# A change to a kernel

A Trainium2 kernel in raw Bass. Each change is traced through the code before it is run; then its result is given, and at the end why.

## The inputs

From the reference program:

~~~python
D_MODEL = 1024
BATCH = 1
SEQ = 512
DEPTH = 2
N_MIXERS = 2
N_A_LAYERS = (DEPTH + 1) // 2
N_B_LAYERS = DEPTH // 2
DIL_CONFIGS = ((128, 1), (512, 4), (2048, 16))
N_GROUPS = len(DIL_CONFIGS)
A_HEADS = 8
A_HEAD_DIM = 128
A_WIDTH = A_HEADS * A_HEAD_DIM
A_QKV_COLS = 3 * N_GROUPS * A_WIDTH
B_HEADS = 8
Q_LORA = 256
KV_LORA = 128
NOPE_DIM = 128
ROPE_DIM = 64
V_DIM = 128
QK_DIM = NOPE_DIM + ROPE_DIM
B_IN_COLS = Q_LORA + KV_LORA + ROPE_DIM
D_FF = 4 * D_MODEL
ROPE_THETA = 10000.0
EPS = 1e-6
Q_BLOCK = 128
NEG_FILL = -1e30
DEPTH_2 = 1
D_MIX = D_MODEL
D_ATTN = D_MIX // 2
D_LRU = D_MIX - D_ATTN
HEAD_DIM = 64
V_DIM_2 = 2 * HEAD_DIM
N_ATTN_HEADS = D_ATTN // V_DIM_2
N_LRU_BLOCKS = 8
LRU_BLOCK = D_LRU // N_LRU_BLOCKS
CONV_WIDTH = 4
CONV_PAD = (CONV_WIDTH // 2, CONV_WIDTH - 1 - CONV_WIDTH // 2)
LRU_C = 8.0
MIX_IN = 3 * D_ATTN + 2 * D_LRU
D_FF_2 = ((8 * D_MODEL // 3 + 127) // 128) * 128
N_SUB = 3
_first_inputs = second_inputs
def setup_inputs(seed=0):
    out = dict(first_inputs(seed))
    for name, value in second_inputs(seed + 1).items():
        if name != "x":
            out[name + "_2"] = value
    return out
def setup_inputs(seed=0):
    import zlib
    import numpy as np
    out = dict(_drawn_inputs(seed))
    spreads = {}
    factors = {'norm_mix': 3.663,
     'a_q_gain': 8.0,
     'a_k_gain': 8.0,
     'b_q_a_gain': 8.0,
     'b_kv_a_gain': 4.324,
     'b_q_gain': 8.0,
     'b_k_gain': 8.0,
     'b_ada_2': 4.08,
     'norm_g_2': 4.033,
     'lru_lambda_2': 25.167,
     'conv_w_2': 5.209,
     'conv_b_2': 8.0,
     'lru_w_gate_2': 5.924,
     'lru_b_gate_2': 8.0}
    for name, (base, spread) in spreads.items():
        noise = np.random.default_rng([zlib.crc32(name.encode()), seed]).standard_normal(out[name].shape)
        drawn = base * np.exp(spread * noise) if base else spread * noise
        out[name] = __import__('jax').numpy.asarray(drawn.astype(out[name].dtype))
    for name, factor in factors.items():
        out[name] = (out[name] * factor).astype(out[name].dtype)
    return out
~~~

## The kernel

This version passes the check below. Parts that the changes do not touch are left out, as marked.

~~~python
from contextlib import ExitStack
import numpy as np
import concourse.bass as bass
from concourse import mybir
F32 = mybir.dt.float32
F32R = mybir.dt.float32r
I32 = mybir.dt.int32
ALU = mybir.AluOpType
ACT = mybir.ActivationFunctionType
AX = mybir.AxisListType
P = 128
T = 512
RES = 4
D = 1024
KT = D // P
UNIT = KT * P
EPS = 1e-6
HEADS = 8
GROUPS = 3
A_SCALE = 128.0 ** -0.5
B_SCALE = 192.0 ** -0.5
C_SCALE = 64.0 ** -0.5
FFN_CHUNKS = 4
HID = 22
HALF = HID // 2
ADA_COLS = 9 * D // 8
LAMBDA_INIT = 0.2
NEG = -1e30
A_UNITS = HEADS * 9
U_A = 0
U_AO = U_A + A_UNITS
U_F0 = U_AO + KT
U_BIN = U_F0 + FFN_CHUNKS * 16
U_BQ = U_BIN + 4
U_BK = U_BQ + 3
U_BV = U_BK + 1
U_BO = U_BV + 1
U_F1 = U_BO + KT
U_S1 = U_F1 + FFN_CHUNKS * 16
U_MI = U_S1 + 2 * 3 * HALF
U_MO = U_MI + 20
U_S2 = U_MO + KT
UNITS = U_S2 + 2 * 3 * HALF
PRE_V = 16
R2 = U_AO
R3 = U_S1
def slot(u):
    if u < R2:
        return u % 3
    if u < R3:
        return (u - R2) % 4
    return ((R3 - R2) % 4 + (u - R3) % 3) % 4
def slot_use(u):
    return sum(slot(v) == slot(u) for v in range(u))
COLS = {}
def _cols():
    n = 0
    for name, width in (("norm_mix", 16), ("norm_ffn", 16), ("a_q_gain", 3), ("a_k_gain", 3),
                        ("b_q_a_gain", 2), ("b_kv_a_gain", 1), ("b_q_gain", 2), ("b_k_gain", 2),
                        ("c", 8), ("b_ada", 72), ("norm_g", 48), ("subln", 1), ("conv_w", 16),
                        ("conv_b", 4), ("gate_b", 16), ("lru_lambda", 8), ("freq", 1), ("eps", 1),
                        ("one", 1), ("halfpi", 1)):
        COLS[name] = (n, width)
        n += width
    return n
N_COLS = _cols()
def build(nc, stream, x_in, cols_in, lam_in, pos_in, ada_in, gate_in, rope_in, consts_in, mask_in, out, stop="all"):
    with ExitStack() as ctx:
        base = [(nc.sbuf_base + 31) // 32 * 32]
        def at(name, shape, off, dt=F32):
            return nc.alloc_sbuf_tensor_at(name, shape, dt, offset=off)
        def fixed(name, shape, dt=F32):
            t = at(name, shape, base[0], dt)
            n = 4
            for s in shape[1:]:
                n *= s
            base[0] += (n + 31) // 32 * 32
            return t
        x = fixed("x", [P, KT, T])
        h_hi = fixed("h_hi", [P, KT, T], F32R)
        h_lo_off = base[0]
        h_lo = fixed("h_lo", [P, KT, T], F32R)
        raw = fixed("raw", [P, 4, UNIT])
        w_hi = fixed("w_hi", [P, 4, UNIT], F32R)
        w_lo = fixed("w_lo", [P, 4, UNIT], F32R)
        sq = fixed("sq", [P, 2, T])
        nrm = fixed("nrm", [P, 2, T])
        rst = fixed("rst", [P, 2, T])
        ones = fixed("ones", [P, P])
        ident = fixed("ident", [P, P])
        rotm = fixed("rotm", [P, P])
        cols = fixed("cols", [P, N_COLS])
        ada = fixed("ada", [P, 72])
        csilu = fixed("csilu", [P, 8])
        small = fixed("small", [P, 64])
        arena = base[0]
        KB = 1024
        a_oh = at("a_oh", [P, HEADS, T], arena, F32R)
        a_ol = at("a_ol", [P, HEADS, T], arena + 16 * KB, F32R)
        a_qk = at("a_qk", [P, 2, 6, T], arena + 32 * KB)
        a_mask = at("a_mask", [P, RES, 768], arena + 56 * KB)
        a_cos = at("a_cos", [P, T], arena + 68 * KB)
        a_sin = at("a_sin", [P, T], arena + 70 * KB)
        a_raw = at("a_raw", [P, 2, T], arena + 72 * KB)
        a_t3 = at("a_t3", [P, T], arena + 76 * KB)
        a_s = at("a_s", [P, 2, 768], arena + 78 * KB)
        a_pt = at("a_pt", [P, 768], arena + 84 * KB)
        a_v = at("a_v", [P, GROUPS, T], arena + 87 * KB)
        f_hi = at("f_hi", [P, KT, T], arena, F32R)
        f_lo = at("f_lo", [P, KT, T], arena + 16 * KB, F32R)
# ... lines 111 to 130 left out
        b_sin = at("b_sin", [P, T], arena + 90 * KB)
        b_tmp = at("b_tmp", [P, T], arena + 92 * KB)
        b_half = at("b_half", [P, 2, P], arena + 94 * KB)
        y = at("y", [P, KT, T], arena)
        s_hi = at("s_hi", [P, HALF, T], arena + 16 * KB, F32R)
        s_lo = at("s_lo", [P, HALF, T], arena + 38 * KB, F32R)
        s_g = at("s_g", [P, 2, T], arena + 60 * KB)
        s_s = at("s_s", [P, 2, T], arena + 64 * KB)
        s_t = at("s_t", [P, T], arena + 68 * KB)
        c_cos = at("c_cos", [P, T], arena + 92 * KB)
        c_sin = at("c_sin", [P, T], arena + 94 * KB)
        c_ang = at("c_ang", [P, T], arena + 70 * KB)
        c_k = at("c_k", [P, T], arena + 72 * KB)
        c_red = at("c_red", [P, 2, T], arena + 74 * KB)
        c_pos = at("c_pos", [P, T], arena + 78 * KB, I32)
        m_qk = at("m_qk", [P, 8, T], arena)
        m_v = at("m_v", [P, 4, T], arena + 16 * KB)
        m_gl = at("m_gl", [P, 4, T], arena + 24 * KB)
        m_xc = at("m_xc", [P, 4, T], arena + 32 * KB)
        m_a = at("m_a", [P, 4, T], arena + 40 * KB)
        m_m = at("m_m", [P, 4, T], arena + 48 * KB)
        m_b = at("m_b", [P, 4, T], arena + 56 * KB)
        m_xr = at("m_xr", [P, 4, T + 4], arena + 64 * KB)
        m_h = at("m_h", [P, 4, T], arena + 64 * KB)
        m_p = at("m_p", [P, 2, T], arena + 73 * KB)
        m_w = at("m_w", [P, 2, T], arena + 77 * KB)
        m_wt = at("m_wt", [P, 2, T], arena + 81 * KB)
        m_tmp = at("m_tmp", [P, 2, T], arena + 85 * KB)
        gatew = at("gatew", [P, 16, P], arena + 73 * KB)
        assert arena + 96 * KB <= nc.sbuf_usable_end, (arena, nc.sbuf_usable_end)
        psum = ctx.enter_context(nc.psum_tensor("psum", [P, 8, 512], F32))
        def bank(b, n=512, o=0):
            return psum[:, b, o:o + n]
        S = {}
        names = ("gz mm lo hi raw0 raw1 raw2 raw3 x_in par_in tab_in msk_in pre_a pre_v pre_p btab gw_in cpos_in out_st "
                 "A_evac A_sq A_ms A_ln A_rst A_qn A_rt A_rope A_vt A_V A_S A_sm A_nmx A_exp A_rd A_p A_T A_pta A_ptd "
                 "A_PV A_oH A_oL ada0 ada1 ada2 ada3 AD ADm ADc adp "
                 "BI_ev BI_sq BI_ms BI_ln BI_rst BI_s BI_hi BI_lo B_out B_ea B_ed B_sqr B_tmp B_rot B_t B_kr "
                 "P_sq P_ms P_km P_ln P_rst P_op B_S B_mx B_nmx B_exp B_rd B_pn B_T B_pt B_PV B_oH B_oL "
                 "tb_v tb_a tb_x mz M_cv M_hs M_ev M_rot M_c M_qk M_vt M_V M_xc M_g M_sig M_tanh M_exp M_a2 M_m2 M_sqrt M_bx M_h "
                 "M_th M_gl M_rec M_rh M_rl C_S C_mx C_nmx C_exp C_rd C_w C_w2 C_T C_pt C_PV C_o C_sq C_ms C_ln C_rst C_s C_hi C_lo")
        for n in names.split():
            S[n] = ctx.enter_context(nc.semaphore(n))
        for n in ("F_r F_s F_hi F_lo F_x Sw_g Sw_s Sw_hi Sw_lo Sw_out Sw_y R_x MO_y N_sq N_ms N_ln N_rst N_s N_hi N_lo "
                  "Y_sq Y_ms Y_ln Y_rst Y_t Y_x").split():
            S[n] = ctx.enter_context(nc.semaphore(n))
        CREDIT = {"mm": 3, "lo": 3, "A_sm": 1, "A_T": 2, "A_PV": 1, "A_pta": 1, "A_ptd": 1, "A_oL": 1,
                  "AD": 4, "ADm": 1, "ADc": 1, "F_x": 4, "F_s": 2, "F_lo": 2, "B_oL": 1}
        def after(name, idx):
            v = idx + 1 + CREDIT.get(name, 0)
            return S[name], (max(v, 0) if isinstance(v, int) else v)
        def credits(eng, *which):
            for n in which:
                eng.sem_inc(S[n], CREDIT[n])
        def col(name, k=0):
            return cols[:, COLS[name][0] + k:COLS[name][0] + k + 1]
        def f32(t):
            return t.bitcast(F32)
        def tile_of(t, sl, w):
            return t[:, sl, w * P:(w + 1) * P]
        block = ctx.enter_context(nc.Block())
        def b_out(e):
            def ends_unit(f):
                return (f < 12 and f % 4 == 3) or f in (19, 27)
            if ends_unit(e):
                return after("mm", U_BQ + e // 4 if e < 12 else U_BK if e == 19 else U_BV)
            return after("B_out", sum(not ends_unit(f) for f in range(e)))
        def b_evacuated(e):
            return after("B_ea" if e % 2 == 0 else "B_ed", e // 2)
        def sw_out(ph, half, o):
            if o == KT - 1:
                return after("mm", (U_S1, U_S2)[ph] + 33 * half + 32)
            return after("Sw_out", (2 * ph + half) * (KT - 1) + o)
        @block.sync
        def _(sp):
            def load_unit(u, sl, use0):
                sp.wait_ge(*after("lo", u - 3))
                sp.dma_start(raw[:, sl, :], stream[bass.ds(u, 1)].rearrange("a p n -> (a p) n")) \
                  .then_inc(S[f"raw{sl}"], 16)
            def load_ada(c, sl):
                sp.wait_ge(*after("AD", c - 4))
                sp.dma_start(ada_raw[:, sl, :], ada_in[bass.ds(c, 1)].rearrange("a p n -> (a p) n")) \
                  .then_inc(S[f"ada{sl}"], 16)
            sp.dma_start(x[:], x_in).then_inc(S["x_in"], 16)
            sp.dma_start(cols[:], cols_in).then_inc(S["par_in"], 16)
            sp.dma_start(ones[:], consts_in[0]).then_inc(S["tab_in"], 16)
            for u in range(3):
# ... lines 218 to 229 left out
            def ffn_loads(layer):
                with sp.Fori(0, FFN_CHUNKS) as i:
                    for j in range(16):
                        load_unit((U_F0, U_F1)[layer] + i * 16 + j, slot((U_F0, U_F1)[layer] + j), 0)
                        if 2 <= j < 10:
                            load_ada((4 * layer + i) * 8 + j - 2, (j - 2) % 4)
            ffn_loads(0)
            for u in range(U_BIN, U_F1):
                load_unit(u, slot(u), 0)
                if u == U_BIN + 3:
                    sp.wait_ge(*after("F_x", 31))
                    sp.dma_start(b_cos[:], rope_in[2]).then_inc(S["btab"], 16)
                    sp.dma_start(b_sin[:], rope_in[3]).then_inc(S["btab"], 16)
# ... lines 243 to 251 left out
            for k in range(KT):
                sp.wait_ge(*after("Y_x", 16 + k))
                sp.dma_start(out[:, k, :], x[:, k, :]).then_inc(S["out_st"], 16)
            sp.wait_ge(S["out_st"], 16 * KT)
        @block.gpsimd
        def _(pool):
            credits(pool, "lo")
            def low(u, sl):
                pool.wait_ge(*after("hi", u))
                nc.gpsimd.tensor_tensor(w_lo[:, sl, :], raw[:, sl, :], f32(w_hi[:, sl, :]), ALU.subtract) \
                  .then_inc(S["lo"], 1)
# ... lines 263 to 278 left out
        def _(pe):
            credits(pe, "mm", "A_T", "A_PV", "ADm")
            def mm3(o, whi, wlo, xh, xl, start, stop):
                nc.tensor.matmul(o, whi, xh, start=start, stop=False)
                nc.tensor.matmul(o, whi, xl, start=False, stop=False)
                return nc.tensor.matmul(o, wlo, xh, start=False, stop=stop)
# ... lines 285 to 291 left out
            def square_sums(nn, k):
                pe.wait_ge(*after("N_sq", 8 * nn + k))
                nc.tensor.matmul(bank(7), ones[:], sq[:, k % 2, :], start=(k == 0), stop=(k == KT - 1)) \
                  .then_inc(S["N_ms"], 1)
            def y_square_sums(yy, k):
                pe.wait_ge(*after("Y_sq", 8 * yy + k))
                nc.tensor.matmul(bank(7), ones[:], sq[:, k % 2, :], start=(k == 0), stop=(k == KT - 1)) \
                  .then_inc(S["Y_ms"], 1)
            def norm_ready(nn):
                return lambda k: after("N_lo", 8 * nn + k)
            def rotate(src, o):
                return nc.tensor.matmul(o, rotm[:], src, start=True, stop=True)
            def transposes(src, o, n):
                for b in range(n):
                    last = nc.tensor.transpose(o[:, b * P:(b + 1) * P], src[:, b * P:(b + 1) * P], ident[:])
                return last
# ... lines 308 to 373 left out
            def ffn(layer, i, last):
                u0 = (U_F0, U_F1)[layer]
                c = 4 * layer + i
                for j in range(16):
                    if j < 4:
                        pe.wait_ge(*after("F_x", 8 * c + j - 4))
                    elif j < 12:
                        pe.wait_ge(*after("F_s", 8 * c + j - 4))
                    else:
                        pe.wait_ge(*after("F_x", 8 * c + j - 12))
                    sl = slot(u0 + j)
                    if j < 8:
                        unit(u0 + 16 * i + j, sl, bank(j % 4), h_hi, h_lo, norm_ready(1 + 2 * layer) if j == 0 else None)
                    else:
                        unit(u0 + 16 * i + j, sl, bank(j % 4), f_hi, f_lo,
                             (lambda k: after("F_lo", 8 * c + k)) if j == 8 else None)
                    if j == 10:
                        pe.wait_ge(*after("AD", 8 * c + 7))
                        pe.wait_ge(*after("ADc", c - 1))
                        for q in range(9):
                            m = nc.tensor.matmul(bank(6, 1, q), ada_acc[:, q * P:(q + 1) * P], ones[:, 0:1],
                                                 start=True, stop=True)
                        m.then_inc(S["ADm"], 1)
                    if last and j >= 10:
                        square_sums(2 + 2 * layer, j - 10) if layer == 0 else square_sums(4, j - 10)
                if last:
                    nn = 2 + 2 * layer
                    square_sums(nn, 6)
                    square_sums(nn, 7)
            def swiglu(ph, half):
                u0 = (U_S1, U_S2)[ph] + 33 * half
                c = 2 * ph + half
                for n in range(30):
                    e = n - 6
                    if e >= 22:
                        pe.wait_ge(*after("Sw_y", 8 * c + e - 22))
                    elif e >= 0:
                        pe.wait_ge(*after("Sw_s", HALF * c + e // 2))
                    elif c > 0:
                        pe.wait_ge(*after("Sw_y", 8 * c + e))
                    o = bank(n % 6)
                    if n < 22:
                        unit(u0 + n, slot(u0 + n), o, h_hi, h_lo, norm_ready((4, 6)[ph]) if n == 0 and half == 0 else None)
                        continue
                    d = n - 22
                    for k in range(HALF):
                        w = HALF * d + k
                        u = u0 + 22 + w // KT
                        if w % KT == 0:
                            pe.wait_ge(*after("lo", u))
                        if d == 0:
                            pe.wait_ge(*after("Sw_lo", HALF * c + k))
                        m = mm3(o, tile_of(w_hi, slot(u), w % KT), tile_of(w_lo, slot(u), w % KT),
                                s_hi[:, k, :], s_lo[:, k, :], k == 0, k == HALF - 1)
                        if w % KT == KT - 1:
                            m.then_inc(S["mm"], 1)
                    if d < KT - 1:
                        m.then_inc(S["Sw_out"], 1)
                    if half == 1 and d >= 2:
                        y_square_sums(2 * ph, d - 2)
                if half == 1:
                    y_square_sums(2 * ph, 6)
                    y_square_sums(2 * ph, 7)
# ... lines 437 to 447 left out
            a_head(8, 0, project=False)
            outward(U_AO, a_oh, a_ol, lambda k: after("A_oL", k), lambda o: after("R_x", o - 4), lambda k: square_sums(1, k))
            with pe.Fori(0, FFN_CHUNKS - 1) as i:
                ffn(0, i, False)
            ffn(0, FFN_CHUNKS - 1, True)
            def b_sum(o):
                pe.wait_ge(*after("BI_sq", o))
                part = slice(0, 64) if o == 3 else slice(0, P)
                nc.tensor.matmul(bank(4 + max(o - 1, 0)), ones[part, :], sq[part, o % 2, :], start=(o != 1), stop=(o != 0)) \
                  .then_inc(S["BI_ms"], 1)
# ... lines 458 to 462 left out
            def b_rotate(c):
                pe.wait_ge(*after("B_tmp", c))
                rotate(b_tmp[:], bank(7)).then_inc(S["B_rot"], 1)
# ... lines 466 to 529 left out
            def b_head(h, par, first=False, prepare=True):
                for r in range(4):
                    b_step(h, par, r, turn=not (first and r < 1), values=not (first and r < 2))
                    if r == 1 and prepare:
                        b_prepare(h + 1, 1 - par)
# ... lines 535 to 546 left out
            b_step(8, 0, 1, scores=False, turn=False)
            outward(U_BO, h_hi, h_lo, lambda k: after("B_oL", k), lambda o: after("R_x", 8 + o - 4), lambda k: square_sums(3, k))
            with pe.Fori(0, FFN_CHUNKS - 1) as i:
                ffn(1, i, False)
            ffn(1, FFN_CHUNKS - 1, True)
            def x_sums(nn):
                for k in range(KT):
                    square_sums(nn, k)
# ... lines 555 to 612 left out
            def c_sum(hd):
                pe.wait_ge(*after("C_sq", hd))
                pe.wait_ge(*after("C_ln", hd - 1))
                nc.tensor.matmul(bank(7), ones[:], sq[:, hd % 2, :], start=True, stop=True).then_inc(S["C_ms"], 1)
# ... lines 617 to 620 left out
            def mixed(k):
                return after("C_lo", k) if k < 4 else after("M_rl", k - 4)
            outward(U_MO, h_hi, h_lo, mixed, lambda o: after("MO_y", o - 4), lambda k: y_square_sums(1, k))
            x_sums(6)
            swiglu(1, 0)
            swiglu(1, 1)
        @block.scalar
        def _(act):
            A = nc.scalar.activation
            def split(u, u0=None, more=0):
                u0 = u if u0 is None else u0
                if u0 >= UNITS:
                    return
                act.wait_ge(S[f"raw{slot(u0)}"], 16 * (slot_use(u0) + more + 1))
                act.wait_ge(*after("mm", u - 3))
                A(w_hi[:, slot(u0), :], raw[:, slot(u0), :], ACT.Copy).then_inc(S["hi"], 1)
            def squares(nn, k, src, ready):
                act.wait_ge(*ready)
                act.wait_ge(*after("N_ms", 8 * nn + k - 2))
                A(sq[:, k % 2, :], src, ACT.Square).then_inc(S["N_sq"], 1)
            def y_squares(yy, k, ready):
                act.wait_ge(*ready)
                act.wait_ge(*after("Y_ms", 8 * yy + k - 2))
                A(sq[:, k % 2, :], y[:, k, :], ACT.Square).then_inc(S["Y_sq"], 1)
            def inverse_root(src, dst, width, ln, lnv, rs):
                A(dst, src, ACT.Ln, bias=col("eps"), scale=1.0 / width).then_inc(S[ln], 1)
                act.wait_ge(*after(ln, lnv))
                A(dst, dst, ACT.Exp, scale=-0.5).then_inc(S[rs], 1)
            def norm(nn, free, shift=None):
                act.wait_ge(*after("N_ms", 8 * nn + 7))
                inverse_root(bank(7), rst[:, 0, :], D, "N_ln", nn, "N_rst")
                if free is not None:
                    act.wait_ge(*after("mm", free))
                for k in range(KT):
                    act.wait_ge(*after("N_s", 8 * nn + k))
                    if shift is None:
                        A(h_hi[:, k, :], nrm[:, k % 2, :], ACT.Copy).then_inc(S["N_hi"], 1)
                    else:
                        A(h_hi[:, k, :], nrm[:, k % 2, :], ACT.Identity, bias=shift(k)).then_inc(S["N_hi"], 1)
            def a_head(h, par, project=True, attend=True, h0=0):
                more = (h - h0) * 3
# ... lines 662 to 697 left out
            def outward(u0, rx, nn):
                for o in range(KT):
                    split(u0 + o + 2)
                    if o >= 1:
                        squares(nn, o - 1, x[:, o - 1, :], after(rx[0], rx[1] + o - 1))
                squares(nn, 7, x[:, 7, :], after(rx[0], rx[1] + 7))
            def ffn(layer, i, last):
                u0 = (U_F0, U_F1)[layer]
                c = 4 * layer + i
                for j in range(16):
                    u = u0 + 16 * i + j
                    if last:
                        split(u + 2)
                    else:
                        split(u + 2, u0 + j + 2, 4 * i)
                    if j < 8:
                        act.wait_ge(*after("mm", u))
                        act.wait_ge(*after("F_s", 8 * c + j - 2))
                        A(f_r[:, j % 2, :], bank(j % 4), ACT.Relu).then_inc(S["F_r"], 1)
                    if 1 <= j < 9:
                        act.wait_ge(*after("F_s", 8 * c + j - 1))
                        if j == 1:
                            act.wait_ge(*after("mm", u0 + 16 * i - 1))
                        A(f_hi[:, j - 1, :], f_s[:, (j - 1) % 2, :], ACT.Copy).then_inc(S["F_hi"], 1)
                    if last and j >= 9:
                        squares(2 + 2 * layer, j - 9, x[:, j - 9, :], after("F_x", 8 * c + j - 9))
                if last:
                    squares(2 + 2 * layer, 7, x[:, 7, :], after("F_x", 8 * c + 7))
            def swiglu(ph, half):
                u0 = (U_S1, U_S2)[ph] + 33 * half
                c = 2 * ph + half
                act.preload_act_table_set("silu_and_others")
                for j in range(33):
                    split(u0 + j + 2)
                    if j < 22 and j % 2 == 0:
                        q = HALF * c + j // 2
                        act.wait_ge(*after("mm", u0 + j))
                        act.wait_ge(*after("Sw_s", q - 2))
                        A(s_g[:, q % 2, :], bank(j % 6), ACT.Silu).then_inc(S["Sw_g"], 1)
                    if 2 <= j <= 22 and j % 2 == 0:
                        q = HALF * c + j // 2 - 1
                        act.wait_ge(*after("Sw_s", q))
                        if j == 2 and c > 0:
                            act.wait_ge(*after("mm", u0 - 1))
                        A(s_hi[:, j // 2 - 1, :], s_s[:, q % 2, :], ACT.Copy).then_inc(S["Sw_hi"], 1)
                    for d in range(KT - 1):
                        if half == 1 and 22 + (HALF * d + HALF - 1) // KT == j - 1:
                            y_squares(2 * ph, d, after("Sw_y", 8 * c + d))
                if half == 1:
                    y_squares(2 * ph, KT - 1, after("Sw_y", 8 * c + KT - 1))
            def post_norm(yy, nn):
                act.preload_act_table_set("natural_log_exp_and_others")
                act.wait_ge(*after("Y_ms", 8 * yy + 7))
                inverse_root(bank(7), rst[:, 1, :], D, "Y_ln", yy, "Y_rst")
                if nn is not None:
                    for k in range(KT):
                        squares(nn, k, x[:, k, :], after("Y_x", 8 * yy + k))
            credits(act, "A_pta")
            act.preload_act_table_set("silu_and_others")
            act.wait_ge(S["par_in"], 32)
            A(csilu[:], cols[:, COLS["c"][0]:COLS["c"][0] + 8], ACT.Silu).then_inc(S["pre_a"], 1)
            act.preload_act_table_set("natural_log_exp_and_others")
            for k in range(KT):
                squares(0, k, x[:, k, :], (S["x_in"], 16))
            split(0)
            split(1)
            norm(0, None)
            lam = COLS["lru_lambda"][0]
            act.wait_ge(*after("pre_v", 0))
            act.wait_ge(*after("pre_p", 0))
            A(small[:, 14:16], bank(5, 2), ACT.Exp).then_inc(S["pre_a"], 1)
            A(small[:, 16:24], cols[:, lam:lam + 8], ACT.Abs).then_inc(S["pre_a"], 1)
            act.wait_ge(*after("pre_a", 2))
            A(small[:, 24:32], small[:, 16:24], ACT.Exp, scale=-1.0).then_inc(S["pre_a"], 1)
            act.wait_ge(*after("pre_v", 1))
            A(small[:, 16:24], small[:, 32:40], ACT.Ln).then_inc(S["pre_a"], 1)
            a_head(0, 0, attend=False)
            with act.Fori(0, 3) as i:
                a_head(2 * i + 1, 1, h0=1)
                a_head(2 * i + 2, 0, h0=2)
            a_head(7, 1, h0=7)
            a_head(8, 0, project=False)
            outward(U_AO, ("R_x", 0), 1)
            norm(1, A_UNITS - 1)
            with act.Fori(0, FFN_CHUNKS - 1) as i:
                ffn(0, i, False)
            ffn(0, FFN_CHUNKS - 1, True)
            norm(2, U_BIN - 1 - 8)
            def b_evac(e):
                if e < 8:
                    dst = b_qn[:, e, :]
                elif e < 12:
                    dst = b_qr[:, e - 8, :]
                elif e < 20:
                    dst = b_kn[:, e - 12, :]
                else:
                    half, tok = divmod(e - 20, 4)
                    dst = b_v[:, tok, half * 512:(half + 1) * 512]
                return dst
            for o in range(4):
                split(U_BIN + o + 2)
                act.wait_ge(*after("mm", U_BIN + o))
                A(b_lat[:, o, :], bank(o), ACT.Copy).then_inc(S["BI_ev"], 1)
                act.wait_ge(*after("BI_ev", o))
                act.wait_ge(*after("BI_ms", o - 2))
                A(sq[:, o % 2, :], b_lat[:, o, :], ACT.Square).then_inc(S["BI_sq"], 1)
            act.wait_ge(*after("BI_ms", 1))
            inverse_root(bank(4), rst[:, 0, :], 256, "BI_ln", 0, "BI_rst")
            act.wait_ge(*after("BI_ms", 2))
            inverse_root(bank(5), rst[:, 1, :], 128, "BI_ln", 1, "BI_rst")
            for t in range(3):
                act.wait_ge(*after("BI_s", t))
                A(b_lh[:, t, :], nrm[:, t % 2, :], ACT.Copy).then_inc(S["BI_hi"], 1)
            act.wait_ge(*after("BI_ms", 3))
            A(b_krms[:], bank(6), ACT.Copy).then_inc(S["BI_ev"], 1)
            for e in range(0, 28, 2):
                if e in (0, 4, 8, 12, 20):
                    split({0: U_BK - 1, 4: U_BK, 8: U_BV, 12: U_BO, 20: U_BO + 1}[e])
                act.wait_ge(*b_out(e))
                A(b_evac(e), bank(e % 4), ACT.Copy).then_inc(S["B_ea"], 1)
                if e in (8, 10):
                    c = e - 8
                    act.wait_ge(*after("B_ea", e // 2))
                    A(b_sqr[:, c, :], b_qr[:, c, :], ACT.Square).then_inc(S["B_sqr"], 1)
                    act.wait_ge(*after("B_ed", e // 2))
                    A(b_sqr[:, c + 1, :], b_qr[:, c + 1, :], ACT.Square).then_inc(S["B_sqr"], 1)
            def head_tile(t, h):
                return t[:, h, :] if isinstance(h, int) else t[:, bass.ds(h, 1), :].rearrange("p a n -> p (a n)")
            def b_squares(h):
                for n, t in enumerate((b_qn, b_kn)):
                    act.wait_ge(*after("P_ms", 2 * h + n - 2))
                    A(sq[:, n, :], head_tile(t, h), ACT.Square).then_inc(S["P_sq"], 1)
            def b_roots(h):
                act.wait_ge(*after("P_ms", 2 * h))
                act.wait_ge(*after("P_op", 5 * h - 1))
                inverse_root(bank(6), rst[:, 0, :], 192, "P_ln", 2 * h, "P_rst")
                act.wait_ge(*after("P_km", h))
                inverse_root(nrm[:, 1, :], rst[:, 1, :], 192, "P_ln", 2 * h + 1, "P_rst")
            def b_step(h, par, r, soft=True, turn=True):
                m = 4 * h + r
                if turn:
                    act.wait_ge(*after("B_T", m - 1))
                    act.wait_ge(*after("B_PV", m - 3))
                    A(b_pt[:, (r - 1) % 2, :], bank(2 + (r - 1) % 2), ACT.Copy).then_inc(S["B_pt"], 1)
                if soft:
                    act.wait_ge(*after("B_nmx", m))
                    act.wait_ge(*after("B_T", m - 2))
                    A(b_p[:, r % 2, :], bank(r % 2), ACT.Exp, bias=small[:, 2 + r % 2:3 + r % 2], scale=B_SCALE,
                      accum_out=small[:, 4 + r % 2:5 + r % 2]).then_inc(S["B_exp"], 1)
            def b_output(h, par):
                act.wait_ge(*after("B_PV", 4 * h + 3))
                A(head_tile(h_hi, h), bank(4 + par), ACT.Copy).then_inc(S["B_oH"], 1)
            def b_head(h, par, first=False, prepare=True):
                for r in range(4):
                    b_step(h, par, r, turn=not (first and r < 1))
                    if r == 0 and prepare:
                        b_squares(h + 1)
                    if r == 2 and not first:
                        b_output(h - 1, 1 - par)
                    if r == 2 and prepare:
                        b_roots(h + 1)
            b_squares(0)
            b_roots(0)
            b_head(0, 0, first=True)
            with act.Fori(0, 3) as i:
                b_head(2 * i + 1, 1)
                b_head(2 * i + 2, 0)
            b_head(7, 1, prepare=False)
            b_step(8, 0, 0, soft=False)
            b_output(7, 1)
            outward(U_BO, ("R_x", 8), 3)
            norm(3, U_F1 - 1)
            with act.Fori(0, FFN_CHUNKS - 1) as i:
                ffn(1, i, False)
            ffn(1, FFN_CHUNKS - 1, True)
            def ada_col(sub, kind, k):
                c = 24 * sub + 8 * kind + k
                return ada[:, c:c + 1]
            act.dma_start(c_pos[:], pos_in).then_inc(S["cpos_in"], 16)
            act.wait_ge(*after("adp", 6))
            norm(4, U_S1 - 9, lambda k: ada_col(0, 0, k))
            act.preload_act_table_set("silu_and_others")
            for s in range(2):
                act.wait_ge(*after("tb_v", s))
                A((c_cos, c_sin)[s][:], c_red[:, s, :], ACT.Sin).then_inc(S["tb_a"], 1)
            swiglu(0, 0)
            swiglu(0, 1)
            post_norm(0, 5)
            act.wait_ge(*after("gz", 0))
            for b in range(2):
                act.dma_start(gatew[64 * b:64 * b + 64, :, 64 * b:64 * b + 64], gate_in[b]).then_inc(S["gw_in"], 16)
            norm(5, U_S1 + 21 + 33, lambda k: ada_col(1, 0, k))
            def m_evac(n):
                u = U_MI + n
                split(u + 2)
                act.wait_ge(*after("mm", u))
                if n < 4:
                    dst = m_xr[:, n, 2:2 + T].rearrange("p (i r) -> p r i", r=RES)
                    src = bank(n % 2).rearrange("p (r i) -> p r i", r=RES)
                elif n < 8:
                    dst, src = m_gl[:, n - 4, :], bank(n % 2)
                else:
                    if n >= 10:
                        act.wait_ge(*(after("M_c", 2 * (n - 10)) if n < 18 else after("M_vt", n - 18)))
                        if n < 18:
                            act.wait_ge(*after("M_rot", n - 10))
                    dst, src = m_tmp[:, n % 2, :], bank(n % 2)
                A(dst, src, ACT.Copy).then_inc(S["M_ev"], 1)
            def m_sigmoids(d, t):
                for g, dst in enumerate((m_a, m_b)):
                    e = 8 * d + 2 * t + g
                    act.wait_ge(*after("M_g", e))
                    if d == 1:
                        act.wait_ge(*after("M_h", t))
                    A(dst[:, t, :], bank(2 + e % 4), ACT.Sigmoid, bias=col("gate_b", (2 * d + g) * 4 + t)).then_inc(S["M_sig"], 1)
            def m_tanhs(d, t):
                act.wait_ge(*after("M_sig", 8 * d + 2 * t))
                act.wait_ge(*after("pre_v", PRE_V - 1))
                A(m_m[:, t, :], m_a[:, t, :], ACT.Tanh, scale=small[:, 40 + 4 * d + t:41 + 4 * d + t]).then_inc(S["M_tanh"], 1)
            def m_exps(d):
                for t in range(4):
                    act.wait_ge(*after("M_tanh", 4 * d + t))
                    A(m_a[:, t, :], m_a[:, t, :], ACT.Exp, scale=small[:, 48 + 4 * d + t:49 + 4 * d + t]).then_inc(S["M_exp"], 1)
            def m_sqrts(d):
                for t in range(4):
                    act.wait_ge(*after("M_m2", 4 * d + t))
                    A(m_m[:, t, :], m_m[:, t, :], ACT.Sqrt).then_inc(S["M_sqrt"], 1)
            for n in range(20):
                m_evac(n)
                if 8 <= n < 12:
                    m_sigmoids(0, n - 8)
                if 9 <= n < 13:
                    m_tanhs(0, n - 9)
                if n == 12:
                    m_exps(0)
# ... lines 933 to 944 left out
            act.preload_act_table_set("natural_log_exp_and_others")
            def c_step(m, soft=True, turn=True):
                if turn:
                    act.wait_ge(*after("C_T", m - 1))
                    act.wait_ge(*after("C_PV", m - 3))
                    A(m_wt[:, (m - 1) % 2, :], bank(4 + (m - 1) % 2), ACT.Copy).then_inc(S["C_pt"], 1)
                if soft:
                    act.wait_ge(*after("C_nmx", m))
                    if m == 0:
                        act.wait_ge(*after("M_g", 15))
                    act.wait_ge(*after("C_w2", m - 1))
                    for s in range(2):
                        A(m_p[:, s, :], bank(2 * (m % 2) + s), ACT.Exp, bias=small[:, 2 + s:3 + s], scale=C_SCALE,
                          accum_out=small[:, 4 + s:5 + s]).then_inc(S["C_exp"], 1)
            def c_output(hd):
                act.wait_ge(*after("C_PV", 4 * hd + 3))
                A(m_tmp[:, hd % 2, :], bank(6), ACT.Copy).then_inc(S["C_o"], 1)
                act.wait_ge(*after("C_o", hd))
                A(sq[:, hd % 2, :], m_tmp[:, hd % 2, :], ACT.Square).then_inc(S["C_sq"], 1)
            def c_norm(hd):
                act.wait_ge(*after("C_ms", hd))
                inverse_root(bank(7), rst[:, hd % 2, :], P, "C_ln", hd, "C_rst")
                act.wait_ge(*after("C_s", hd))
                A(h_hi[:, hd, :], nrm[:, hd % 2, :], ACT.Copy).then_inc(S["C_hi"], 1)
            act.wait_ge(*after("mm", U_MO - 1))
            for m in range(17):
                c_step(m, m < 16, m >= 1)
                if m >= 6 and m % 4 == 2:
                    c_output(m // 4 - 1)
                if m >= 7 and m % 4 == 3:
                    c_norm(m // 4 - 1)
                if m % 4 == 0 and m >= 4:
                    t = m // 4 - 1
                    act.wait_ge(*after("M_rec", t))
                    A(h_hi[:, 4 + t, :], m_gl[:, t, :], ACT.Copy).then_inc(S["M_rh"], 1)
            c_output(3)
            c_norm(3)
            for o in range(KT):
                split(U_MO + o + 2)
                if o >= 1:
                    y_squares(1, o - 1, after("MO_y", o - 1))
            y_squares(1, 7, after("MO_y", 7))
            post_norm(1, 6)
            norm(6, U_MO + 7, lambda k: ada_col(2, 0, k))
            swiglu(1, 0)
            swiglu(1, 1)
            post_norm(2, None)
        @block.vector
        def _(dve):
            V = nc.vector
            credits(dve, "A_sm", "A_ptd", "A_oL", "AD", "ADc", "F_x", "F_s", "F_lo", "B_oL")
            def norm(nn, gain, shift=None, src=None):
                def low(k):
                    dve.wait_ge(*after("N_hi", 8 * nn + k))
                    if shift is None:
                        V.tensor_tensor(h_lo[:, k, :], nrm[:, k % 2, :], f32(h_hi[:, k, :]), ALU.subtract).then_inc(S["N_lo"], 1)
                    else:
                        V.scalar_tensor_tensor(out=h_lo[:, k, :], in0=nrm[:, k % 2, :], scalar=shift(k), in1=f32(h_hi[:, k, :]),
                                               op0=ALU.add, op1=ALU.subtract).then_inc(S["N_lo"], 1)
                dve.wait_ge(*after("N_rst", nn))
                for k in range(KT):
                    if k >= 2:
                        dve.wait_ge(*after("N_lo", 8 * nn + k - 2))
                    V.scalar_tensor_tensor(out=nrm[:, k % 2, :], in0=x[:, k, :], scalar=gain(k), in1=rst[:, 0, :],
                                           op0=ALU.mult, op1=ALU.mult).then_inc(S["N_s"], 1)
                    if k >= 1:
                        low(k - 1)
                low(7)
            pre = [0]
            def link(ins):
                pre[0] += 1
                ins.then_inc(S["pre_v"], 1)
                dve.wait_ge(S["pre_v"], pre[0])
            dve.wait_ge(S["par_in"], 32)
            link(V.tensor_tensor(small[0:64, 12:14], small[0:64, 8:12:2], small[0:64, 9:12:2], ALU.mult))
            norm(0, lambda k: col("norm_mix", k))
            e_, u_, w_, z_ = small[:, 24:32], small[:, 32:40], small[:, 40:48], small[:, 48:56]
            lam = cols[:, COLS["lru_lambda"][0]:COLS["lru_lambda"][0] + 8]
            dve.wait_ge(*after("pre_a", 3))
            link(V.tensor_scalar(u_, e_, 1.0, None, ALU.add))
            link(V.tensor_scalar(w_, u_, -1.0, None, ALU.add))
            link(V.tensor_scalar(z_, w_, 0.0, None, ALU.is_equal))
            link(V.tensor_tensor(w_, w_, z_, ALU.add))
            link(V.reciprocal(w_, w_))
            dve.wait_ge(*after("pre_a", 4))
            link(V.tensor_tensor(w_, w_, small[:, 16:24], ALU.mult))
            link(V.tensor_tensor(w_, w_, z_, ALU.add))
# ... lines 1032 to 1057 left out
            def a_value(h, j):
                dve.wait_ge(*after("A_vt", 3 * h + j - 6))
                if not isinstance(h, int) or h >= 1:
                    dve.wait_ge(*after("A_PV", 4 * h - 1))
                V.tensor_copy(a_v[:, j - 6, :], bank(7)).then_inc(S["A_V"], 1)
# ... lines 1063 to 1105 left out
            def outward(u0, n0):
                for o in range(KT):
                    dve.wait_ge(*after("mm", u0 + o))
                    V.tensor_tensor(x[:, o, :], x[:, o, :], bank(o % 4), ALU.add).then_inc(S["R_x"], 1)
            def ffn(layer, i):
                u0 = (U_F0, U_F1)[layer]
                c = 4 * layer + i
                for j in range(16):
                    u = u0 + 16 * i + j
                    if j < 8:
                        dve.wait_ge(*after("F_r", 8 * c + j))
                        dve.wait_ge(*after("F_lo", 8 * c + j - 2))
                        V.tensor_tensor(f_s[:, j % 2, :], f_r[:, j % 2, :], bank(j % 4), ALU.mult).then_inc(S["F_s"], 1)
                    if 1 <= j < 9:
                        dve.wait_ge(*after("F_hi", 8 * c + j - 1))
                        V.tensor_tensor(f_lo[:, j - 1, :], f_s[:, (j - 1) % 2, :], f32(f_hi[:, j - 1, :]), ALU.subtract) \
                         .then_inc(S["F_lo"], 1)
                    if j < 8:
                        dve.wait_ge(S[f"ada{j % 4}"], 16 * (2 * c + j // 4 + 1))
                        if j == 0:
                            dve.wait_ge(*after("ADm", c - 1))
                            V.tensor_scalar(ada_acc[:], ada_raw[:, 0, :], csilu[:, 0:1], None, ALU.mult).then_inc(S["AD"], 1)
                        else:
                            dve.wait_ge(*after("AD", 8 * c + j - 1))
                            V.scalar_tensor_tensor(out=ada_acc[:], in0=ada_raw[:, j % 4, :], scalar=csilu[:, j:j + 1],
                                                   in1=ada_acc[:], op0=ALU.mult, op1=ALU.add).then_inc(S["AD"], 1)
                    if j == 11:
                        dve.wait_ge(*after("ADm", c))
                        V.tensor_copy(ada[:, bass.ds(9 * c, 9)], bank(6, 9)).then_inc(S["ADc"], 1)
                    if j >= 8:
                        dve.wait_ge(*after("mm", u))
                        o = j - 8
                        V.tensor_tensor(x[:, o, :], x[:, o, :], bank(j % 4), ALU.add).then_inc(S["F_x"], 1)
            outward(U_AO, 0)
            norm(1, lambda k: col("norm_ffn", k))
# ... lines 1141 to 1181 left out
            def head_tile(t, h):
                return t[:, h, :] if isinstance(h, int) else t[:, bass.ds(h, 1), :].rearrange("p a n -> p (a n)")
# ... lines 1184 to 1196 left out
            def b_key_sum(h):
                dve.wait_ge(*after("P_ms", 2 * h + 1))
                dve.wait_ge(*after("P_ln", 2 * h - 1))
                V.tensor_tensor(nrm[:, 1, :], bank(7), b_krms[:], ALU.add).then_inc(S["P_km"], 1)
# ... lines 1201 to 1212 left out
            def b_output(h, par):
                dve.wait_ge(*after("B_oH", h))
                V.tensor_tensor(head_tile(h_lo, h), bank(4 + par), f32(head_tile(h_hi, h)), ALU.subtract).then_inc(S["B_oL"], 1)
# ... lines 1216 to 1242 left out
            ffn(1, FFN_CHUNKS - 1)
            def ada_cols(sub, kind):
                c = 24 * sub + 8 * kind
                return ada[:, c:c + 8]
            def gains(n):
                c = COLS["norm_g"][0] + 8 * n
                return cols[:, c:c + 8]
# ... lines 1250 to 1257 left out
            dve.wait_ge(*after("adp", 6))
            def ada_col(sub, kind):
                return lambda k: ada[:, 24 * sub + 8 * kind + k:24 * sub + 8 * kind + k + 1]
            norm(4, ada_col(0, 1), ada_col(0, 0))
            tc = [0]
            def step(ins):
                tc[0] += 1
                ins.then_inc(S["tb_x"], 1)
                dve.wait_ge(S["tb_x"], tc[0])
            ROUND = 1.5 * 2.0 ** 23
            TWO_PI = (6.28125, 0.00193500518798828125, 3.0199159819459e-07)
# ... lines 1269 to 1282 left out
            def swiglu(ph, half):
                c = 2 * ph + half
                u0 = (U_S1, U_S2)[ph] + 33 * half
                def low(q, jj):
                    dve.wait_ge(*after("Sw_hi", q))
                    V.tensor_tensor(s_lo[:, jj, :], s_s[:, q % 2, :], f32(s_hi[:, jj, :]), ALU.subtract).then_inc(S["Sw_lo"], 1)
                for jj in range(HALF):
                    q = HALF * c + jj
                    dve.wait_ge(*after("Sw_g", q))
                    dve.wait_ge(*after("mm", u0 + 2 * jj + 1))
                    if jj >= 2:
                        dve.wait_ge(*after("Sw_lo", q - 2))
                    V.tensor_tensor(s_s[:, q % 2, :], s_g[:, q % 2, :], bank((2 * jj + 1) % 6), ALU.mult).then_inc(S["Sw_s"], 1)
                    if jj >= 1:
                        low(q - 1, jj - 1)
                low(HALF * c + HALF - 1, HALF - 1)
                for d in range(KT):
                    dve.wait_ge(*sw_out(ph, half, d))
                    o = bank((22 + d) % 6)
                    if half == 0:
                        V.tensor_copy(y[:, d, :], o).then_inc(S["Sw_y"], 1)
                    else:
                        V.tensor_tensor(y[:, d, :], y[:, d, :], o, ALU.add).then_inc(S["Sw_y"], 1)
            def post_norm(yy):
                dve.wait_ge(*after("Y_rst", yy))
                gate = ada_col(yy, 2)
                def add(k):
                    dve.wait_ge(*after("Y_t", 8 * yy + k))
                    V.tensor_tensor(x[:, k, :], x[:, k, :], nrm[:, k % 2, :], ALU.add).then_inc(S["Y_x"], 1)
                for k in range(KT):
                    if k >= 2:
                        dve.wait_ge(*after("Y_x", 8 * yy + k - 2))
                    V.scalar_tensor_tensor(out=nrm[:, k % 2, :], in0=y[:, k, :], scalar=gate(k), in1=rst[:, 1, :],
                                           op0=ALU.mult, op1=ALU.mult).then_inc(S["Y_t"], 1)
                    if k >= 1:
                        add(k - 1)
                add(7)
# ... lines 1320 to 1415 left out
            def c_max(m):
                dve.wait_ge(*after("C_S", m))
                V.tensor_reduce(mx, psum[:, 2 * (m % 2):2 * (m % 2) + 2, :], AX.X, ALU.max).then_inc(S["C_mx"], 1)
                dve.wait_ge(*after("C_mx", m))
                V.tensor_scalar(nmx, mx, -C_SCALE, None, ALU.mult).then_inc(S["C_nmx"], 1)
# ... lines 1421 to 1438 left out
            for o in range(KT):
                dve.wait_ge(*after("mm", U_MO + o))
                V.tensor_copy(y[:, o, :], bank(o % 4)).then_inc(S["MO_y"], 1)
            post_norm(1)
            norm(6, ada_col(2, 1), ada_col(2, 0))
# ... lines 1444 to 1446 left out
def table(d):
    freqs = np.float32(10000.0) ** (-np.arange(0, d, 2, dtype=np.float32) / np.float32(d))
    ang = np.arange(T, dtype=np.float32)[None, :] * freqs[:, None]
    return np.cos(ang).astype(np.float32), np.sin(ang).astype(np.float32)
def by_residue(a):
    return np.ascontiguousarray(a.reshape(a.shape[:-1] + (T // RES, RES)).swapaxes(-1, -2).reshape(a.shape))
# ... lines 1453 to 1480 left out
def tiles(w):
    k, n = w.shape
    return w.reshape(k // P, P, n // P, P).transpose(0, 2, 1, 3)
def units_by_column(w):
    t = tiles(w)
    return t.transpose(1, 2, 0, 3).reshape(t.shape[1], P, -1)
def units_of(ts):
    ts = np.asarray(ts)
    return ts.reshape(-1, KT, P, P).transpose(0, 2, 1, 3).reshape(-1, P, UNIT)
def columns(v):
    return np.asarray(v).reshape(-1, P).T
def kernel(**inputs):
# ... lines 1493 to 1499 left out
    def ffn_units(w1, w2):
        up, down = units_by_column(w1), tiles(w2)
        for c in range(FFN_CHUNKS):
            parts.append(up[8 * c:8 * c + 8])
            parts.append(down[8 * c:8 * c + 8].transpose(1, 2, 0, 3).reshape(KT, P, UNIT))
# ... lines 1505 to 1515 left out
    def swiglu_units(w_in, w_out):
        up = units_by_column(w_in).reshape(2, HID, P, UNIT)
        down = tiles(w_out)
        for c in range(2):
            parts.append(up[:, HALF * c:HALF * (c + 1)].transpose(1, 0, 2, 3).reshape(-1, P, UNIT))
            parts.append(units_of(down[HALF * c:HALF * (c + 1)].transpose(1, 0, 2, 3).reshape(-1, P, P)))
    swiglu_units(a["ffn1_w_in_2"][0], a["ffn1_w_out_2"][0])
    mi = units_by_column(a["w_mix_in_2"][0])
    parts.append(np.concatenate([mi[12:20], mi[0:12]]))
    parts.append(units_by_column(a["w_mix_out_2"][0]))
    swiglu_units(a["ffn2_w_in_2"][0], a["ffn2_w_out_2"][0])
    stream = np.concatenate(parts)
    assert stream.shape == (UNITS, P, UNIT), stream.shape
    consts, ropes, mask, freq = constants()
    rope_gain = [np.concatenate([a[n][0, 128:]] * 2) for n in ("b_q_gain", "b_k_gain")]
    cols = {
        "norm_mix": columns(a["norm_mix"]), "norm_ffn": columns(a["norm_ffn"]),
        "a_q_gain": columns(a["a_q_gain"]), "a_k_gain": columns(a["a_k_gain"]),
        "b_q_a_gain": columns(a["b_q_a_gain"]), "b_kv_a_gain": columns(a["b_kv_a_gain"]),
        "b_q_gain": np.stack([a["b_q_gain"][0, :128], rope_gain[0]], axis=1),
        "b_k_gain": np.stack([a["b_k_gain"][0, :128], rope_gain[1]], axis=1),
        "c": columns(a["c_2"]), "b_ada": columns(a["b_ada_2"]), "norm_g": columns(a["norm_g_2"]),
        "subln": columns(a["subln_g_2"]), "conv_w": columns(a["conv_w_2"]), "conv_b": columns(a["conv_b_2"]),
        "gate_b": columns(a["lru_b_gate_2"]), "lru_lambda": columns(a["lru_lambda_2"]), "freq": freq,
        "eps": np.full((P, 1), EPS, np.float32), "one": np.ones((P, 1), np.float32),
        "halfpi": np.full((P, 1), np.pi / 2, np.float32),
    }
    for name, (_, width) in COLS.items():
        assert cols[name].shape == (P, width), name
    gate = a["lru_w_gate_2"][0].reshape(2, 2, 4, 2, 64, 64).transpose(3, 4, 0, 1, 2, 5).reshape(2, 64, 16, 64)
    lam = np.stack([a["lambda_q_2"][0, 0], a["lambda_k_2"][0, 0], a["lambda_q_2"][0, 1], a["lambda_k_2"][0, 1]], axis=1)
    arrays = {
        "stream": stream,
        "x_in": by_residue(a["x"][0].T).reshape(KT, P, T).transpose(1, 0, 2),
        "cols_in": np.concatenate([cols[n] for n in COLS], axis=1),
        "lam_in": lam,
        "pos_in": np.broadcast_to(by_residue(a["positions_2"])[0], (P, T)),
        "ada_in": a["w_ada_2"][0].reshape(KT, P, 8, ADA_COLS).transpose(2, 0, 1, 3).reshape(64, P, ADA_COLS),
        "gate_in": gate,
        "rope_in": ropes,
        "consts_in": consts,
        "mask_in": mask,
    }
    nc = bacc.Bacc("TRN2", target_bir_lowering=False, num_devices=1)
    aps = {}
    for name, v in arrays.items():
        arrays[name] = np.ascontiguousarray(v)
        aps[name] = nc.dram_tensor(name, v.shape, mybir.dt.from_np(v.dtype), kind="ExternalInput").ap()
    out = nc.dram_tensor("out", (P, KT, T), F32, kind="ExternalOutput").ap()
    build(nc, **aps, out=out)
    r = run_bass_kernel_spmd(nc, [arrays], core_ids=[0])
    got = np.asarray(r.results[0]["out"])
    return np.ascontiguousarray(got.reshape(P, KT, RES, T // RES).transpose(3, 2, 1, 0).reshape(1, T, D))
~~~

## The check

Each version is built for the chip and then run in the instruction-level simulator with its race detector on. The run must end, and the outputs must be finite and agree with the reference within bounds. A version can fail by a data race, a semaphore race, a deadlock, NaN or inf, wrong values, a read of memory that it has not written, or a refusal by the build. The simulator fills memory that was never written with NaN and refuses most reads of bytes that still belong to an earlier tile.

## Change 1, to the kernel above

~~~diff
--- before.py
+++ after.py
@@ -64,6 +64,7 @@
         n += width
     return n
 N_COLS = _cols()
+DB={}
 def build(nc, stream, x_in, cols_in, lam_in, pos_in, ada_in, gate_in, rope_in, consts_in, mask_in, out, stop="all"):
     with ExitStack() as ctx:
         base = [(nc.sbuf_base + 31) // 32 * 32]
@@ -782,6 +783,7 @@
             with act.Fori(0, FFN_CHUNKS - 1) as i:
                 ffn(0, i, False)
             ffn(0, FFN_CHUNKS - 1, True)
+            act.dma_start(DB[0], x[:]).then_inc(S["out_st"],16); act.wait_ge(S["out_st"],16)
             norm(2, U_BIN - 1 - 8)
             def b_evac(e):
                 if e < 8:
@@ -875,6 +877,7 @@
                 return ada[:, c:c + 1]
             act.dma_start(c_pos[:], pos_in).then_inc(S["cpos_in"], 16)
             act.wait_ge(*after("adp", 6))
+            act.dma_start(DB[1], x[:]).then_inc(S["out_st"],16); act.wait_ge(S["out_st"],32)
             norm(4, U_S1 - 9, lambda k: ada_col(0, 0, k))
             act.preload_act_table_set("silu_and_others")
             for s in range(2):
@@ -886,6 +889,7 @@
             act.wait_ge(*after("gz", 0))
             for b in range(2):
                 act.dma_start(gatew[64 * b:64 * b + 64, :, 64 * b:64 * b + 64], gate_in[b]).then_inc(S["gw_in"], 16)
+            act.dma_start(DB[2], x[:]).then_inc(S["out_st"],16); act.wait_ge(S["out_st"],48)
             norm(5, U_S1 + 21 + 33, lambda k: ada_col(1, 0, k))
             def m_evac(n):
                 u = U_MI + n
@@ -985,6 +989,7 @@
                     y_squares(1, o - 1, after("MO_y", o - 1))
             y_squares(1, 7, after("MO_y", 7))
             post_norm(1, 6)
+            act.dma_start(DB[3], x[:]).then_inc(S["out_st"],16); act.wait_ge(S["out_st"],64)
             norm(6, U_MO + 7, lambda k: ada_col(2, 0, k))
             swiglu(1, 0)
             swiglu(1, 1)
@@ -1562,6 +1567,8 @@
         arrays[name] = np.ascontiguousarray(v)
         aps[name] = nc.dram_tensor(name, v.shape, mybir.dt.from_np(v.dtype), kind="ExternalInput").ap()
     out = nc.dram_tensor("out", (P, KT, T), F32, kind="ExternalOutput").ap()
+    dbg=[]
+    k_DB=DB;k_DB[0]=nc.dram_tensor("dbg0",(P,KT,T),F32,kind="ExternalOutput").ap();k_DB[1]=nc.dram_tensor("dbg1",(P,KT,T),F32,kind="ExternalOutput").ap();k_DB[2]=nc.dram_tensor("dbg2",(P,KT,T),F32,kind="ExternalOutput").ap();k_DB[3]=nc.dram_tensor("dbg3",(P,KT,T),F32,kind="ExternalOutput").ap();
     build(nc, **aps, out=out)
     r = run_bass_kernel_spmd(nc, [arrays], core_ids=[0])
     got = np.asarray(r.results[0]["out"])
~~~

### Trace

1. Hunks in order.
 - A module dict `DB={}`.
 - After `ffn(0, FFN_CHUNKS - 1, True)` on Activation: a DMA of `x[:]` to `DB[0]`, +16 on `out_st`, wait 16.
 - After the `adp` wait: `DB[1]`, wait 32.
 - After the `gatew` loads: `DB[2]`, wait 48.
 - After `post_norm(1, 6)`: `DB[3]`, wait 64.
 - In `kernel`: four DRAM tensors `dbg0..dbg3` of (P, KT, T) F32, stored in `DB` before `build`.

2. Names and shapes. `k_DB=DB` aliases the module dict, and `build` reads `DB[0]` to `DB[3]` only after they are filled. `x` is `[P, KT, T]` F32 and each target is (128, 8, 512) F32, so neither shape nor dtype changes. Activation already issues DMAs (`c_pos`, `gatew`), and the Trainium skill's DMA page gives plain copies to SP or ACT. No SBUF is added. Legality closes.

3. Does the `DB[0]` copy read `x` while VectorE still writes it? The last `squares(2 + 2 * layer, 7, ...)` waits `after("F_x", 8 * c + 7)` with c = 3: 31 + 1 + 4 = 36, which is 4 credits and 32 adds. All adds have completed. The next writes are `R_x` 8..15, behind `mm` at `U_BO`, whose `hi` splits Activation issues only after `wait_ge(S["out_st"],16)`. The pair is ordered on both sides.

4. `DB[1]`: `ffn(1, ...)` ends in a wait on `F_x` 63, value 68, so `x` is settled. The next write is `Y_x` 0, needing `Y_rst` from Activation after the wait for 32. Ordered.

5. `DB[2]`: `post_norm(0, 5)` runs `squares` with waits on `Y_x` 0..7, so all eight adds are done. The next `x` write is `Y_x` 8, after Activation's later `Y_rst`. `DB[3]`: `post_norm(1, 6)` waits through `Y_x` 15, and `Y_x` 16 needs the third `Y_rst`. Both close by those waits. The four DRAM targets are distinct.

6. Can the added waits hang? At each, the only issued increments on `out_st` are Activation's own: 16, 32, 48, 64, one DMA in flight each time. Each needs only its DMA to land. SP, PE, Pool and VectorE merely stall on Activation meanwhile. No cycle.

7. Who else uses `out_st`? SP's tail: `sp.dma_start(out[:, k, :], x[:, k, :]).then_inc(S["out_st"], 16)` for k = 0..7, each after `Y_x` 16 + k, then `sp.wait_ge(S["out_st"], 16 * KT)`, i.e. 128. These printed lines are unchanged. Does SP start before Activation's fourth wait? `Y_x` 16 requires `post_norm(2, None)` on Activation, later than its wait for 64. So Activation's waits are unambiguous, and the semaphore stands at 64 when the first output store is issued.

8. Count at the tail. Before the change: 8 stores × 16 = 128, so the wait for 128 required every increment. Now: start 64; after store 0, 80; store 1, 96; store 2, 112; store 3, 128; full total 192. The wait passes with 64 of the 128 store increments. Could the last stores be held by something else? Each store waits on its `Y_x` before issue, but issue is not landing, and no later wait on `out_st` is printed.

9. Which increments meet 128? The Trainium skill's DMA page says that completion is not FIFO per issuing engine and that two DMAs in flight sharing a semaphore can fill each other's count. With up to eight stores in flight, any mix of 64 engine increments satisfies the wait. Stores 4..7, or parts of any, may be outstanding when SP leaves the block. Their increments are unordered with that wait and with whatever ends or clears `out_st`.

10. Do values suffer? The arithmetic is unchanged and `x` is not overwritten after the stores issue, so a finished store carries correct data. An ordered-queue model would make the wait mean four stores, yet still leave 64 increments past it.

11. Weighing. The data accesses to `x` close through `F_x` and `Y_x`, and the added waits end. The one fault stands on every schedule: SP's final threshold of 128 against a total of 192, met by interchangeable increments. A semaphore race is the forecast; the remaining doubt is whether the detector accepts surplus increments at the kernel's end.

Verdict before the run: it fails with a semaphore race (chance of passing: 22 in 100).

### Result

The version failed with a semaphore race.

~~~text
SemaphoreRace: SP (I-15864) waits for semaphore $118 out_st >= 128, which can be met by SP (I-683) (incremented it to 80), SP (I-685) (incremented it to 96), SP (I-687) (incremented it to 112), SP (I-689) (incremented it to 128) and also by SP (I-691) (incremented it to 144), SP (I-693) (incremented it to 160), SP (I-695) (incremented it to 176), SP (I-697) (incremented it to 192): on hardware the wait may pass after either.
~~~

## Trying a fix

Steps 8 and 9 found this: Activation's four copies leave `out_st` at 64, so SP's wait for 128 counts any four stores of the eight that raise it to 80 through 192. One repair is to make that final wait require all twelve DMAs, 192.

~~~diff
--- before.py
+++ after.py
@@ -254,5 +254,5 @@
                 sp.wait_ge(*after("Y_x", 16 + k))
                 sp.dma_start(out[:, k, :], x[:, k, :]).then_inc(S["out_st"], 16)
-            sp.wait_ge(S["out_st"], 16 * KT)
+            sp.wait_ge(S["out_st"], 16 * (KT + 4))
         @block.gpsimd
         def _(pool):
~~~

The threshold becomes 16 * 12 = 192, the whole total: 64 from the four debug copies and 128 from the eight stores, so no increment is surplus and the wait can still be met. Activation's waits for 16, 32, 48 and 64 keep one copy in flight, and SP's first store follows them through `Y_x` 16. The risk left is a second fault that the first hid, such as an access of `x` in left-out lines; steps 3 to 5 speak against it. Chance of passing: 93 in 100.

The patched version passed the check.

The run confirms that a threshold of 192, the whole total, clears the race and can be reached, and it shows no second fault behind the first; the patched version was not run on a chip. The patch cures the fault: the last wait again needs all eight output stores. The words "any four stores of the eight" above are too narrow for a chip: as step 9 has it, the 64 increments that the wait for 128 still lacked may come from parts of all eight stores. It gives up nothing of the change, but the 4 in `16 * (KT + 4)` must follow the number of debug copies.

## Why change 1 failed

A wait proves that particular DMAs have landed only if increments of others cannot fill its count. The rule comes from the message, and the Trainium skill's DMA page backs it for DMAs in flight on one semaphore. The passing kernel was protected because `out_st` had only the eight stores, so `16 * KT` was the full total.

On a chip the wait may pass with output stores still in flight. Whether the end of the kernel would otherwise cover them is not settled by the code or the skill, and is not run.

The trace in hindsight. Steps 7 to 9 decided it, and they hold. The result settles the doubt in step 11 whether the checker accepts surplus increments: here it refuses a wait that they can help to meet. Steps 3 to 6 found the reads of `x` ordered by the `F_x` and `Y_x` waits and the added waits free of a cycle; the patched version keeps the same copies and waits in the same places and passes, which agrees with both. Step 3 took the link from `mm` to Activation's splits through PE code that is partly left out. The doubt about harm on a chip stays open.

To carry over. When added DMAs increment a semaphore that a later absolute threshold already counts, re-add the total: if the threshold is below the sum of the increments issued by then, the wait does not prove that all those transfers landed. An increment that the wait does not count is safe when it is ordered after the wait, or after the increments that the wait counts; it races when it is ordered after neither and can help to meet the wait in place of one that is counted, as here.
